# A change to a kernel

A Trainium2 kernel in raw Bass. Each change is traced through the code before it is run; then its result is given, and at the end why.

## The inputs

From the reference program:

~~~python
D_MODEL = 1024
BATCH = 1
SEQ = 2048
DEPTH = 1
DEC_BATCH = 8
DEC_SEQ = 8
PAST_LEN = 2048
PAGE_SIZE = 128
HEAD_DIM = 64
MIX_WIDTH = D_MODEL
A_WIDTH = 3 * MIX_WIDTH // 8
A_HEADS = A_WIDTH // HEAD_DIM
B_WIDTH = 3 * MIX_WIDTH // 8
B_HEADS = B_WIDTH // HEAD_DIM
B_KV_HEADS = B_HEADS // 3
B_KV_WIDTH = B_KV_HEADS * HEAD_DIM
C_WIDTH = MIX_WIDTH - A_WIDTH - B_WIDTH
A_PATTERNS = ((128, 1), (512, 4), (2048, 16))
A_MAX_WINDOW = 2048
B_WINDOW = 128
CONV_WIDTH = 3
FF_DIM = 4 * D_MODEL
NUM_BUCKETS = 32
MAX_DISTANCE = 2048
BLOCK = 128
EPS = 1e-6
SCALE = 1.0 / math.sqrt(HEAD_DIM)
_IN_SIZES = (A_WIDTH, A_WIDTH, A_WIDTH, B_WIDTH, B_KV_WIDTH, B_KV_WIDTH, C_WIDTH, C_WIDTH, C_WIDTH)
IN_WIDTH = sum(_IN_SIZES)
IN_SPLITS = tuple(int(s) for s in np.cumsum(_IN_SIZES)[:-1])
kernel_name = 'hybrid_dilated_swa_conv_decoder_step'
_drawn_inputs = setup_inputs
def setup_inputs(seed: int = 0) -> dict:
    key = jax.random.key(seed)
    ks = jax.random.split(key, 20)
    f32 = jnp.float32
    buf_a = min(A_MAX_WINDOW, PAST_LEN)
    buf_b = min(B_WINDOW, PAST_LEN)
    def nrm(k, shape, s=1.0):
        return s * jax.random.normal(k, shape, f32)
    return {
        'x_prompt': nrm(ks[0], (BATCH, SEQ, D_MODEL)),
        'x_sample': nrm(ks[1], (DEC_BATCH, DEC_SEQ, D_MODEL)),
        'cache_a_k': nrm(ks[2], (DEPTH, DEC_BATCH, buf_a, A_HEADS, HEAD_DIM)),
        'cache_a_v': nrm(ks[3], (DEPTH, DEC_BATCH, buf_a, A_HEADS, HEAD_DIM)),
        'cache_b_k': nrm(ks[4], (DEPTH, DEC_BATCH, buf_b, B_KV_HEADS, HEAD_DIM)),
        'cache_b_v': nrm(ks[5], (DEPTH, DEC_BATCH, buf_b, B_KV_HEADS, HEAD_DIM)),
        'state_conv': nrm(ks[6], (DEPTH, DEC_BATCH, CONV_WIDTH - 1, C_WIDTH)),
        'w_in': nrm(ks[7], (DEPTH, D_MODEL, IN_WIDTH), D_MODEL ** -0.5),
        'w_out': nrm(ks[8], (DEPTH, MIX_WIDTH, D_MODEL), MIX_WIDTH ** -0.5),
        'conv_w': nrm(ks[9], (DEPTH, CONV_WIDTH, C_WIDTH), 0.5),
        'b_sinks': nrm(ks[10], (DEPTH, B_HEADS)),
        'rel_bias': nrm(ks[11], (NUM_BUCKETS, A_HEADS + B_HEADS), 0.5),
        'g_mix_pre': 1.0 + nrm(ks[12], (DEPTH, D_MODEL), 0.1),
        'g_mix_post': 1.0 + nrm(ks[13], (DEPTH, D_MODEL), 0.1),
        'w_up': nrm(ks[14], (DEPTH, D_MODEL, FF_DIM), D_MODEL ** -0.5),
        'w_down': nrm(ks[15], (DEPTH, FF_DIM, D_MODEL), FF_DIM ** -0.5),
        'g_mlp_pre': 1.0 + nrm(ks[16], (DEPTH, D_MODEL), 0.1),
        'g_mlp_post': 1.0 + nrm(ks[17], (DEPTH, D_MODEL), 0.1),
    }
def setup_inputs(seed=0):
    import zlib
    import numpy as np
    out = dict(_drawn_inputs(seed))
    spreads = {}
    factors = {}
    for name, (base, spread) in spreads.items():
        noise = np.random.default_rng([zlib.crc32(name.encode()), seed]).standard_normal(out[name].shape)
        drawn = base * np.exp(spread * noise) if base else spread * noise
        out[name] = __import__('jax').numpy.asarray(drawn.astype(out[name].dtype))
    for name, factor in factors.items():
        out[name] = (out[name] * factor).astype(out[name].dtype)
    return out
~~~

## The kernel

This version passes the check below. Parts that the changes do not touch are left out, as marked.

~~~python
from contextlib import ExitStack
import math
import numpy as np
import concourse.bass as bass
from concourse import mybir
F32 = mybir.dt.float32
F32R = mybir.dt.float32r
ALU = mybir.AluOpType
ACT = mybir.ActivationFunctionType
AX = mybir.AxisListType.X
P = 128
D = 1024
SEQ = 2048
DEC_B, DEC_T = 8, 8
DEC = DEC_B * DEC_T
TOK = SEQ + DEC
TILES = SEQ // P
HD = 64
AH, BH, KVH = 6, 6, 2
# ... lines 20 to 27 left out
DBLK = D // P
FF = 4 * D
EPS = 1e-6
SCALE = HD ** -0.5
# ... lines 32 to 41 left out
class Phase:
# ... lines 43 to 56 left out
    def sem(self, name):
        self.semaphores.append(self.nc.alloc_semaphore(f"{self.name}_{name}"))
# ... lines 59 to 69 left out
        self.phase = ph
# ... lines 71 to 79 left out
    to = out[:, 0:(rows - DEC_T) * width].rearrange("b (x n) -> b x n", x=pieces)
# ... lines 81 to 87 left out
def project(nc, d, handed):
# ... lines 89 to 92 left out
    NG = len(COLS)
# ... lines 94 to 104 left out
    STAGES = ((0, EARLY_TILES), (EARLY_TILES, XT))
# ... lines 106 to 134 left out
    with Phase(nc, "pj", handed.phase) as ph:
# ... lines 136 to 259 left out
        def _(sp):
# ... lines 261 to 292 left out
            def spread_rstd(stage):
                first, last = STAGES[stage]
# ... lines 295 to 341 left out
        def _(pool):
# ... lines 343 to 364 left out
            def sum_weights(n):
# ... lines 366 to 368 left out
                nc.gpsimd.tensor_tensor(at[:, 1, :], at[:, 3, :], at[:, 1, :], ALU.subtract).then_inc(summed, 1)
# ... lines 370 to 372 left out
                nc.gpsimd.tensor_tensor(at[:, 2:4, :], at[:, 2:4, :], at[:, 0:1, :].to_broadcast([P, 2, D // 2]),
                                        ALU.subtract).then_inc(summed, 1)
# ... lines 375 to 388 left out
        def _(pe):
# ... lines 390 to 438 left out
            def turn_rstd(stage):
                first, last = STAGES[stage]
# ... lines 441 to 443 left out
                pe.transpose(rstd_ps(stage)[0:last - first, 0:P], rstd[:, first:last], ident[:, :]).then_inc(rstd_turned, 1)
# ... lines 445 to 489 left out
        def _(act):
# ... lines 491 to 511 left out
            def root(first, last):
                act.wait_ge(act_squared, ACT_SQUARES)
                act.wait_ge(dve_squared, last - ACT_SQUARES)
                nc.scalar.activation(rms[:, first:last], mean[:, first:last], ACT.Sqrt, bias=eps[:]).then_inc(rms_ready, 1)
# ... lines 516 to 534 left out
            def copy_rstd(stage):
                first, last = STAGES[stage]
                act.wait_ge(rstd_turned, stage + 1)
                nc.scalar.copy(rstd_rows[0:last - first, stage, :], rstd_ps(stage)[0:last - first, 0:P]).then_inc(rstd_copied, 1)
# ... lines 539 to 592 left out
        def _(dve):
# ... lines 594 to 598 left out
            nc.vector.tensor_copy(gain[:], acc[3][:, 64:64 + DBLK]).then_inc(gain_ready, 1)
# ... lines 600 to 608 left out
            def invert(stage, first, last):
                dve.wait_ge(rms_ready, stage + 1)
                nc.vector.reciprocal(rstd[:, first:last], rms[:, first:last]).then_inc(rstd_ready, 1)
            def lo_tile(t):
                n = rows_of(t)
                for half in range(2):
# ... lines 615 to 618 left out
                    nc.vector.tensor_tensor(h_lo[at], src[:, :, 0:n], f32(h_hi[at]), ALU.subtract).then_inc(lo_ready, 1)
            def split_lo(i):
                dve.wait_ge(w_hi_ready, i + 1)
                nc.vector.tensor_tensor(w_lo[:, i % 2, :, :], w[:, i % 2, :, :], f32(w_hi[:, i % 2, :, :]),
                                        ALU.subtract).then_inc(w_lo_ready, 1)
# ... lines 624 to 711 left out
def attend(nc, d, keep, early, handed):
# ... lines 713 to 718 left out
        kind, h = HEADS[t]
# ... lines 720 to 724 left out
    JOBS = [(t, "near") if part == 0 else (t, "far") for t in range(len(HEADS))
# ... lines 726 to 728 left out
        kind, h = HEADS[t]
# ... lines 730 to 735 left out
        at = r * GROUPS * P
        return dict(out=4 * g + r, queries=slice(at + g * P, at + (g + 1) * P), keys=slice(at, at + (g + 1) * P), n=(g + 1) * P,
                    values=[4 * b + r for b in range(g + 1)])
    NEAR_UNITS = [[near_tile(2 * i), near_tile(2 * i + 1)] for i in range(TILES // 2)]
    FAR_UNITS = ([[far_tile(0, r) for r in range(4)]] + [[far_tile(1, r), far_tile(1, r + 1)] for r in (0, 2)] +
                 [[far_tile(g, r)] for g in (2, 3) for r in range(4)])
    UNITS = [(j, u) for j in range(len(JOBS)) for u in (NEAR_UNITS if JOBS[j][1] == "near" else FAR_UNITS)]
# ... lines 743 to 761 left out
    STAGES = 3
    with Phase(nc, "at", early.phase) as ph:
# ... lines 764 to 780 left out
        first = ph.sb("first", [P, 1 + BH])
# ... lines 782 to 852 left out
                    to = bass.AP(d["part"].tensor, at, [[PW, P], [P * PW, TILES], [1, VW + 1]])
# ... lines 854 to 856 left out
                        to = bass.AP(d["part"].tensor, g * 4 * P * PW + at, [[RES * PW, P], [PW, RES], [1, VW + 1]])
# ... lines 858 to 899 left out
        def _(pool):
            pool.wait_ge(handed.acc_ready, handed.products)
            nc.gpsimd.memset(v_near[0][:, :, HD:VW], 1.0).then_inc(ones_ready, 1)
            def split(x):
# ... lines 904 to 909 left out
                if what == "q":
# ... lines 911 to 914 left out
                    nc.gpsimd.tensor_tensor(q2[HD:P, t % 2, :], from_raw[HD:P, :], f32(q2[HD:P, t % 2, :]),
                                            ALU.subtract).then_inc(raw_used, 1)
                    pool.wait_ge(raw_used, splits_through(x))
                else:
# ... lines 919 to 923 left out
                    nc.gpsimd.tensor_tensor(k_lo[:, k % 2, :], from_raw, f32(k_hi[:, k % 2, :]),
                                            ALU.subtract).then_inc(raw_used, 1)
# ... lines 926 to 1020 left out
        def _(act):
            act.dma_start(first[:, 1:], d["b_sinks"].partition_broadcast(P)).then_inc(sink_in, 16)
# ... lines 1023 to 1047 left out
        def _(dve):
            nc.vector.memset(first[:, 0:1], -MASKED).then_inc(first_ready, 1)
            dve.wait_ge(sink_in, 16)
            nc.vector.tensor_scalar(first[:, 1:], first[:, 1:], -1.0, None, ALU.mult).then_inc(first_ready, 1)
            def split_start(i):
                x, c = PIECES[i]
                dve.wait_ge(hi_ready, i + 1)
                if x == 0:
                    nc.vector.tensor_tensor(k_lo[:, 0, c], handed.raws[:, 0, c], f32(k_hi[:, 0, c]), ALU.subtract).then_inc(raw_used, 1)
                else:
                    nc.vector.tensor_tensor(q2[HD:P, 0, c], handed.raws[HD:P, 1, c], f32(q2[HD:P, 0, c]), ALU.subtract).then_inc(raw_used, 1)
# ... lines 1059 to 1113 left out
class MergeInputs:
    def __init__(self, ph, handed):
        self.phase, self.ident = ph, handed.ident
# ... lines 1117 to 1120 left out
        self.part = ph.sb("part", [P, PART_SLOTS, NP, PART_W])
# ... lines 1122 to 1144 left out
        cols = tile[:].rearrange("p j c -> p (j c)") if name != "part" else tile[:].rearrange("p s n e -> p (s n e)")
# ... lines 1146 to 1156 left out
    def part_of(self, t):
        if t < PROMPT_TILES:
            flat = self.y[:].rearrange("p j c -> p (j c)")[:, t * NP * PART_W:(t + 1) * NP * PART_W]
            return flat.rearrange("p (n e) -> p n e", e=PART_W)
        return self.part[:, t % PART_SLOTS, :, :]
# ... lines 1162 to 1165 left out
    def mixed(self, g):
        return self.y if g % 2 else self.hx
def load_part(engine, d, m, t):
    if t >= PROMPT_TILES + PART_SLOTS:
        engine.wait_ge(m.merged, 2 * (t - PART_SLOTS + 1))
    engine.dma_start(m.part_of(t), d["part"][t * P:(t + 1) * P, :, :]).then_inc(m.part_sem(t), 16)
def load_conv(engine, d, m, g, j, t0, n):
    to = m.mixed(g)[:, j, AW + BW:AW + BW + 2 * n].rearrange("p (c t) -> p c t", c=2)
    engine.dma_start(to, d["oct"].rearrange("c p t -> p c t")[:, :, t0:t0 + n]).then_inc(m.conv_in[g], 16)
def load_out_weights(engine, d, m, n):
    half, k = divmod(n, 4)
# ... lines 1177 to 1184 left out
def merge_difference(pool, nc, m, t):
# ... lines 1186 to 1191 left out
    nc.gpsimd.tensor_tensor(m.share[:, t, 0:2 * AH].rearrange("p (a h) -> p a h", a=2),
                            m.top[:, t, :].unsqueeze(1).to_broadcast([P, 2, AH]),
                            least[:, 0:2 * AH].rearrange("p (a h) -> p a h", a=2), ALU.subtract).then_inc(m.differed, 1)
# ... lines 1195 to 1211 left out
    share, inverse, part = m.share[:, t, :], m.total[:, t, :], m.part_of(t)
# ... lines 1213 to 1225 left out
def out_and_mlp(nc, d, early):
    SPANS = ((0, 512), (512, 512), (1024, 512), (1536, 576))
    NG = len(SPANS)
    GT = max(n for _, n in SPANS)
    FB = FF // P
    PARTS = 8
    PF = FB // PARTS
    HALF = D // 2
    DF = 2
    PD = DBLK // DF
    OPS = 2 * PD
# ... lines 1237 to 1239 left out
    PAIRS = PROMPT_TILES // 2
    HT = PAIRS * P
    assert NG * PARTS == 4 * DEC_B and MT == ML_TILES and PF == 2 * DF and RAW == 3
    MIX_BLOCKS = (AW + BW) // P
    SAMPLES = MIX_BLOCKS
    LAST = PARTS - 1
    H_AT = (2, 3, 4, 5, 6)
    LEADS = (1, 3)
    assert SPANS[-1][0] + SPANS[-1][1] == TOK and DF * HALF == DBLK * P
    P1, P7, P2, P6, P5, P4, P3 = range(7)
    PRODUCTS = 7
    ONTO = {P2: P1, P3: P5, P4: P7}
    SLOT = (0, 1, 2, 3, 4, 7, 5)
    TOP, LEFT = {P1: 0, P2: DF, P3: DF}, {P1: 0, P2: 0, P3: HALF}
# ... lines 1254 to 1260 stand in the diff
        return 1 if PAIRS <= j < PROMPT_TILES else 0
    def half_of(j, late):
        c = early_half(j) != late
        return slice(c * HALF, (c + 1) * HALF)
    def tiles(g):
        return [(j * P, min(P, SPANS[g][1] - j * P)) for j in range(-(-SPANS[g][1] // P))]
    def has_samples(g):
        return len(tiles(g)) > PROMPT_TILES
    def chunks(g):
        n = SPANS[g][1]
        return [(0, n)] if n <= 512 else [(0, HT), (HT, n - HT)]
    def steps():
        def ops(g):
            return [("op", g, 0, i) for i in range(OPS)]
# ... lines 1275 to 1278 left out
        for step in ops(0):
            yield step
            for k in turns.get(step[3], ()):
                yield "turn", 1, 0, k
        yield "conv", 1, 0, 0
        for step in ops(1):
            yield step
            if 3 <= step[3] < 3 + len(tiles(0)):
                yield "h", 0, 0, step[3] - 3
# ... lines 1288 to 1294 stand in the diff
                for i in range(PRODUCTS):
# ... lines 1296 to 1302 stand in the diff
                            yield "turn", g + 1, 0, k
                        if i == P3:
                            yield "conv", g + 1, 0, 0
                    if part == LAST and g + 1 < NG and i in H_AT[0:len(tiles(g + 1))]:
                        yield "h", g + 1, 0, H_AT.index(i)
    STEPS = list(steps())
    UNITS = [step for step in STEPS if step[0] in ("op", "up", "down")]
    UNIT_OF = {step: n for n, step in enumerate(UNITS)}
    NU = len(UNITS)
    def part_of(step):
        return step[1] * PARTS + step[2]
    def banks_of(step):
        kind, g, part, i = step
        return len(chunks(g)) if kind == "up" else {"turn": 1, "h": 2}.get(kind, 0)
    def sums_of(step):
        kind, g, part, i = step
# ... lines 1319 to 1325 left out
    for step in STEPS:
# ... lines 1327 to 1330 left out
    def sum_at(step, j):
        return FIRST_Q[step] + sums_of(step).index(j)
    BANK, BEFORE = {}, {}
    latest, held = {b: -1 for b in range(Y_BANKS)}, {}
    for step in UNITS:
        kind, g, part, i = step
        for j in sums_of(step):
# ... lines 1338 to 1340 left out
            else:
                bank = min((b for b in latest if b not in held.values()), key=lambda b: latest[b])
                if kind == "down" and i in ONTO.values() and j < PAIRS:
# ... lines 1344 to 1347 left out
    for step in UNITS:
        kind, g, part, i = step
        if kind != "down" and i % 2 == 0:
            LOADS.append((step, (kind, g, part, i + 1)))
        if kind == "down" and i in (P1, P2, P5):
            LOADS.append((step, (kind, g, part, i + 1)))
        if kind == "down" and i == P3:
            LOADS.append((step,))
    for n, load in enumerate(LOADS):
# ... lines 1357 to 1382 stand in the diff
    LAST_RES = len(RES) - MT
    def tile_of(g, j):
# ... lines 1385 to 1398 stand in the diff
        eps = ph.sb("eps", [P, 1])
        gain = ph.sb("gain", [P, D])
        gain_post = ph.sb("gain_post", [P, D])
        gain_pre = ph.sb("gain_pre", [P, D])
        h_hi = ph.sb("h_hi", [P, DBLK, GT], F32R)
        h_lo = ph.sb("h_lo", [P, DBLK, GT], F32R)
        ident, raw, raw_in = early.ident, early.raw, early.raw_in
        w_hi = ph.sb("w_hi", [P, SPLIT, DBLK * P], F32R)
        w_lo = ph.sb("w_lo", [P, SPLIT, DBLK * P], F32R)
        a = ph.sb("a", [P, 2, 2, HT])
        with nc.sbuf_tensor("ml_a_hi_raw", [P, DBLK, GT + DEC], F32) as a_hi_raw:
            pass
        a_hi = ph.sb("a_hi", [P, DBLK, GT + DEC], F32R)
        with nc.sbuf_tensor("ml_a_lo_raw", [P, DBLK, GT - DEC], F32) as a_raw:
            pass
        a_lo = ph.sb("a_lo", [P, DBLK, GT - DEC], F32R)
# ... lines 1415 to 1440 left out
        a_summed = ph.sem("a_summed")
# ... lines 1442 to 1448 left out
        y_added = ph.sem("y_added")
# ... lines 1450 to 1476 left out
        mixed = early.mixed
        y = mixed(NG - 1)
        spare = mixed(NG - 2)
        kept_raw = a_raw[:, KEPT, :]
# ... lines 1481 to 1498 left out
        def wait_hidden(engine, step):
            engine.wait_ge(hidden_done, up_banks(step))
# ... lines 1501 to 1504 left out
        def wait_used(engine, n):
            step = UNITS[n]
            if step[0] == "up":
                engine.wait_ge(filled, FIRST_X[step] + banks_of(step))
            elif sums_of(step):
                engine.wait_ge(y_done, FIRST_Q[step] + len(sums_of(step)))
# ... lines 1511 to 1517 stand in the diff
                engine.wait_ge(w_lo_by_dve, DVE_LOS[n])
            else:
                engine.wait_ge(w_lo_ready, n + 1 - DVE_LOS[n])
# ... lines 1521 to 1525 left out
        def raw_of(n):
            step = UNITS[n]
            load = LOAD_OF[step]
            at, second = raw[:, load % RAW, :], LOADS[load].index(step)
            if step[0] == "up":
                return at.rearrange("p (k m) -> p k m", m=2 * P)[:, :, second * P:(second + 1) * P]
            return at.rearrange("p (k c) -> p k c", c=HALF)[:, second * DF:(second + 1) * DF, :]
        def split_of(part, n):
            return part[:, n % SPLIT, :].rearrange("p (k m) -> p k m", m=P if UNITS[n][0] == "up" else HALF)
# ... lines 1535 to 1537 left out
        def load_res(engine, what, g, j):
            u = RES.index((what, g, j))
            t0, m = tiles(g)[j]
            row = SPANS[g][0] + t0
            if u >= LAST_RES + 2:
                engine.wait_ge(res_used, u - 1 - PART_SLOTS)
            elif u >= 2:
                engine.wait_ge(res_used, u - 1)
            if what == "x":
                frm = xs if row == SEQ else xp[row:row + m, :]
            else:
                c = tile_of(g, j)
                engine.wait_ge(x1_out[c % 4], 16 * (c // 4 + 1))
                frm = d["x1"][row:row + m, :]
            engine.dma_start(res[0:m, u % 2, :], frm).then_inc(res_in[u % 2], 16)
        def store_y(engine, g, j):
            t0, m = tiles(g)[j]
            row = SPANS[g][0] + t0
            engine.wait_ge(res_used, RES.index(("x1", g, j)) + 1)
            engine.dma_start(y_s if row == SEQ else y_p[row:row + m, :], mixed(g)[0:m, j, :]).then_inc(y_out, 16)
# ... lines 1558 to 1587 left out
        def _(sp):
            def load_raw(load):
# ... lines 1590 to 1592 left out
                if kind == "up":
                    sp.dma_start(to.rearrange("p (k m) -> p k m", m=2 * P), up_v[(part * PF + i) // 2]).then_inc(landed, 16)
# ... lines 1595 to 1620 left out
            for place in range(2, 2 + PART_SLOTS):
# ... lines 1622 to 1625 left out
                sp.dma_start(closing_res(place), d["x1"][row:row + m, :]).then_inc(ahead_in[place - 2], 16)
# ... lines 1627 to 1637 left out
        def _(pool):
# ... lines 1639 to 1642 left out
            def add_residual(what, g, j):
                u, m = RES.index((what, g, j)), tiles(g)[j][1]
                at = mixed(g)[0:m, j, :]
                pool.wait_ge(scaled, u + 1)
                pool.wait_ge(res_in[u % 2], 16 * (u // 2 + 1))
                nc.gpsimd.tensor_tensor(at, at, res[0:m, u % 2, :], ALU.add).then_inc(res_used, 1)
            def split_lo(n):
# ... lines 1650 to 1652 left out
                nc.gpsimd.tensor_tensor(split_of(w_lo, n), raw_of(n), f32(split_of(w_hi, n)),
                                        ALU.subtract).then_inc(w_lo_ready, 1)
            def low(at, his, slot, frm):
                pool.wait_ge(a_hi_done, 7 * at + his)
                nc.gpsimd.tensor_tensor(a_lo[:, slot, :], frm, f32(a_hi[:, slot, 0:2 * HT]), ALU.subtract).then_inc(a_lo_done, 1)
            def low_samples(part, stage):
                first, last = ((0, 2), (2, 6))[stage]
                pool.wait_ge(sample_hi, 2 * part + stage + 1)
                nc.gpsimd.tensor_tensor(a_hi[:, first:last, GT:], sample_raw[:, first:last, :], f32(a_hi[:, first:last, GT - DEC:GT]),
                                        ALU.subtract).then_inc(sample_lo, 1)
# ... lines 1663 to 1669 left out
            def gain_second(place):
# ... lines 1671 to 1675 left out
                else:
                    pool.wait_ge(y_added, whole_sum(j) + 1)
# ... lines 1678 to 1680 left out
            for n in range(NU):
                step = UNITS[n]
                kind, g, part, i = step
                at = part_of(step)
                split_lo(n + AHEAD)
                if kind == "up" and i == DF and has_samples(g):
# ... lines 1687 to 1699 stand in the diff
                if step in (("op", 0, 0, 1), ("op", 0, 0, 2)):
                    merge_denominators(pool, nc, early, MERGED_EARLY + step[3] - 1)
                    combine(MERGED_EARLY + step[3] - 1)
                if merge_at(step, 4) is not None:
# ... lines 1704 to 1714 left out
        def _(pe):
# ... lines 1716 to 1758 left out
            def product_op(n):
# ... lines 1760 to 1770 left out
                for j, (t0, m) in enumerate(tiles(g)):
                    q = sum_at(("op", g, part, half * PD + PD - 1), j)
                    if k0 == 0 and BEFORE[q] >= 0:
                        pe.wait_ge(y_added, BEFORE[q] + 1)
# ... lines 1775 to 1803 left out
            def product_samples(step, q, hi, lo):
                both, out = y_ps[BANK[q]][0:2 * DEC, :], y_ps[BANK[q]][0:DEC, :]
                first = SAMPLE_SLOT[step[3]]
# ... lines 1807 to 1810 left out
            def product_down(n):
# ... lines 1812 to 1816 left out
                for j in sums_of(step):
                    q = sum_at(step, j)
                    pe.wait_ge(y_added, BEFORE[q] + 1)
# ... lines 1820 to 1846 left out
        def _(act):
# ... lines 1848 to 1866 left out
            def hi_conv(g):
# ... lines 1868 to 1870 left out
                for c in range(2):
                    col = AW + BW + c * P
                    to = halves(g)[0][:, MIX_BLOCKS + c, 0:PROMPT_TILES * P].rearrange("p (j t) -> p j t", t=P)
                    nc.scalar.copy(to, mixed(g)[:, 0:PROMPT_TILES, col:col + P]).then_inc(conv_hi, 1)
# ... lines 1875 to 1885 left out
            def relu(step):
                kind, g, part, i = step
                at = part_of(step)
                if i == 0 and at:
                    act.wait_ge(a_summed, 4 * at)
# ... lines 1891 to 1912 left out
            def high(slot, frm):
                nc.scalar.copy(a_hi[:, slot, 0:2 * HT], frm).then_inc(a_hi_done, 1)
            def high_samples(part, stage):
                first, last = ((0, 2), (2, 6))[stage]
                nc.scalar.copy(a_hi[:, first:last, GT - DEC:GT], sample_raw[:, first:last, :]).then_inc(sample_hi, 1)
            def rms_of(which, g, j, src):
                v, m = NORMS.index((which, g, j)), tiles(g)[j][1]
                act.wait_ge(squared, v)
                nc.scalar.activation(square[0:m, :], src, ACT.Square, scale=D ** -0.5,
                                     accum_out=sumsq[0:m, v:v + 1]).then_inc(squared, 1)
                act.wait_ge(squared, v + 1)
                nc.scalar.activation(rms[0:m, v:v + 1], sumsq[0:m, v:v + 1], ACT.Sqrt, bias=eps[0:m, :]).then_inc(rms_ready, 1)
            def store_x1(g, j):
                c, (t0, m) = tile_of(g, j), tiles(g)[j]
# ... lines 1927 to 1959 stand in the diff
                kind, g, part, i = step
                at = part_of(step)
                if step == ("turn", 0, 0, 2):
# ... lines 1963 to 1972 left out
                else:
                    split_hi(n + AHEAD)
                    if kind == "up":
                        if i == DF:
                            act.wait_ge(y_done, FIRST_Q[step])
                            wait_hidden(act, ("up", g, part, DF - 1))
                            high(SLOT[P1], a[:, 0, :, :].rearrange("p f t -> p (f t)"))
                            if has_samples(g):
                                high_samples(part, 0)
                            act.wait_ge(a_summed, 4 * at + 1)
                            high(SLOT[P7], a_raw[:, SLOT[P7], :])
                        if i == PF - 1 and has_samples(g):
                            act.wait_ge(sample_lo, 2 * part + 1)
                            nc.scalar.activation(a_hi[:, 6:8, GT - DEC:], f32(a_hi[:, 0:2, GT - DEC:]), ACT.Copy,
# ... lines 1987 to 1995 stand in the diff
                        act.wait_ge(a_summed, 4 * at + 3)
                        high(SLOT[P6], a_raw[:, SLOT[P6], :])
                    if kind == "down" and i == P7:
                        high(SLOT[P5], a_raw[:, SLOT[P5], :])
                        high(SLOT[P4], a_raw[:, SLOT[P4], :])
                    if kind == "down" and i == P2:
                        act.wait_ge(a_summed, 4 * at + 4)
                        high(SLOT[P3], a_raw[:, SLOT[P3], :])
# ... lines 2004 to 2006 left out
                    if kind == "op" and i == PD:
                        load_res(act, "x", g, 0)
                        load_res(act, "x", g, 1)
                    if kind != "up":
                        norms(step)
# ... lines 2012 to 2023 stand in the diff
                                act.wait_ge(early.rows_out, 16 * (DEC_B // 2))
                                act.dma_start(mixed(g + 1)[0:DEC, PROMPT_TILES, 0:AW + BW], d["mix"]).then_inc(mix_in, 16)
                    if kind == "up" and i == PF - 1 and part % 2 == 0:
# ... lines 2027 to 2031 left out
            for place, j in enumerate(CLOSING_ORDER):
# ... lines 2033 to 2036 left out
                else:
                    act.wait_ge(y_added, (closing_sum(P2, j) if j < PAIRS else closing_sum(P5, j - PAIRS)) + 1)
# ... lines 2039 to 2041 left out
            for place, j in enumerate(CLOSING_ORDER):
# ... lines 2043 to 2046 left out
                else:
                    act.wait_ge(y_added, whole_sum(j) + 1)
# ... lines 2049 to 2058 left out
        def _(dve):
            nc.vector.memset(eps[:], EPS).then_inc(eps_ready, 1)
            done = {"steps": 0, "lower": 0}
            def lo_mix(step):
# ... lines 2063 to 2066 left out
                if k == SAMPLES:
                    nc.vector.tensor_tensor(a_hi[:, 0:MIX_BLOCKS, GT:], src[:, 0:MIX_BLOCKS * DEC].rearrange("p (k m) -> p k m", m=DEC),
                                            f32(a_hi[:, 0:MIX_BLOCKS, GT - DEC:GT]), ALU.subtract).then_inc(emptied, 1)
                else:
                    hi, lo = (part[:, k, 0:PROMPT_TILES * P] for part in halves(g))
                    nc.vector.tensor_tensor(lo, src[:, :], f32(hi), ALU.subtract).then_inc(emptied, 1)
            def lo_conv(g):
                hi, lo = halves(g)
                for c in range(2):
# ... lines 2076 to 2078 left out
                    nc.vector.tensor_tensor(lo[at].rearrange("p (j t) -> p j t", t=P), mixed(g)[:, 0:PROMPT_TILES, col:col + P],
                                            f32(hi[at]).rearrange("p (j t) -> p j t", t=P), ALU.subtract).then_inc(conv_lo, 1)
                if has_samples(g):
                    dve.wait_ge(conv_hi, convs_through(g))
                    frm = mixed(g)[:, PROMPT_TILES, AW + BW:AW + BW + 2 * DEC].rearrange("p (c t) -> p c t", c=2)
                    nc.vector.tensor_tensor(a_hi[:, MIX_BLOCKS:, GT:], frm, f32(a_hi[:, MIX_BLOCKS:, GT - DEC:GT]),
                                            ALU.subtract).then_inc(conv_lo, 1)
            def lo_h(step):
                kind, g, part, j = step
                t0, n = tiles(g)[j]
                for half in range(2):
# ... lines 2090 to 2093 left out
                    nc.vector.tensor_tensor(h_lo[at], src, f32(h_hi[at]), ALU.subtract).then_inc(emptied, 1)
            def a_sum(to, one, other, op):
                nc.vector.tensor_tensor(to, one, other, op).then_inc(a_summed, 1)
            def first_sums(step):
                kind, g, part, i = step
                wait_hidden(dve, ("up", g, part, DF - 1))
                a_sum(a_raw[:, SLOT[P7], :].rearrange("p (f t) -> p f t", t=HT), a[:, 0, :, :], a[:, 1, :, :], ALU.subtract)
            def second_sums(step):
                kind, g, part, i = step
                at = part_of(step)
# ... lines 2104 to 2116 stand in the diff
            def split_lo(n):
                if n >= NU or not lo_by_dve(n):
                    return
                dve.wait_ge(w_hi_ready, n + 1)
                nc.vector.tensor_tensor(split_of(w_lo, n), raw_of(n), f32(split_of(w_hi, n)), ALU.subtract).then_inc(w_lo_by_dve, 1)
# ... lines 2122 to 2125 left out
            def add_op(step):
                kind, g, part, i = step
                half = i // PD
                for j in range(len(tiles(g))):
                    m = tiles(g)[j][1]
                    q = sum_at(step, j)
                    to, src = mixed(g)[0:m, j, half * HALF:(half + 1) * HALF], y_ps[BANK[q]]
# ... lines 2133 to 2135 left out
                    if m == DEC:
                        dve.wait_ge(y_added, q)
                        lowered(src[m:2 * m, :])
                        nc.vector.tensor_tensor(to, src[0:m, :], lower[:], ALU.add).then_inc(y_added, 1)
                    else:
                        nc.vector.tensor_copy(to, src[:, :]).then_inc(y_added, 1)
            def add_sum(to, src, fresh):
                if fresh:
                    nc.vector.tensor_copy(to, src).then_inc(y_added, 1)
                else:
                    nc.vector.tensor_tensor(to, src, to, ALU.add).then_inc(y_added, 1)
# ... lines 2147 to 2168 left out
            def share(g):
                dve.wait_ge(y_added, FIRST_Q[("up", g + 1, 0, 0)])
# ... lines 2171 to 2174 left out
            def samples_done(late):
                at = y[:, PROMPT_TILES, half_of(PROMPT_TILES, late)]
                dve.wait_ge(y_added, closing_sum(P3 if late else P2, PROMPT_TILES) + 1)
# ... lines 2178 to 2183 left out
            def scale(which, g, j, to, frm, by):
                v, m = NORMS.index((which, g, j)), tiles(g)[j][1]
# ... lines 2186 to 2188 left out
            def first_norm(g, j):
                m = tiles(g)[j][1]
                at = mixed(g)[0:m, j, :]
                if g == 0 and j == 0:
                    dve.wait_ge(gain_in, 32)
                scale("post", g, j, at, at, gain_post).then_inc(scaled, 1)
            def second_norm(g, j):
                c, m = tile_of(g, j), tiles(g)[j][1]
# ... lines 2197 to 2219 stand in the diff
                dve.wait_ge(first_squared, place + 1)
                nc.vector.tensor_scalar(part, part, EPS, None, ALU.add).then_inc(first_eps, 1)
            def finish_last(place):
# ... lines 2223 to 2225 left out
                first, second = half_of(j, False), half_of(j, True)
# ... lines 2227 to 2231 left out
                nc.vector.scalar_tensor_tensor(y[0:m, j, first], y[0:m, j, first], rstd[0:m, v:v + 1], kept[:, first],
# ... lines 2233 to 2235 left out
            def close():
# ... lines 2237 to 2241 left out
                dve.wait_ge(y_added, closing_sum(P6, 1) + 1)
# ... lines 2243 to 2267 left out
            for step in STEPS:
# ... lines 2269 to 2276 left out
                else:
# ... lines 2278 to 2284 left out
                    if kind == "up":
                        if g and part == 0 and i == 0:
                            share(g - 1)
                        if i == DF:
                            first_sums(step)
                            low(at, 1, SLOT[P1], a[:, 0, :, :].rearrange("p f t -> p (f t)"))
                            low(at, 2, SLOT[P7], a_raw[:, SLOT[P7], :])
                        norms(step)
                        if i == PF - 1:
                            second_sums(step)
                    elif kind == "op" and sums_of(step):
                        add_op(step)
                    elif kind == "down" and not closing:
# ... lines 2298 to 2305 stand in the diff
                        merge_lowest(dve, nc, early, MERGED_EARLY)
                        merge_lowest(dve, nc, early, MERGED_EARLY + 1)
                    if step in (("op", 0, 0, 1), ("op", 0, 0, 2)):
                        merge_invert(dve, nc, early, MERGED_EARLY + i - 1)
                    if kind != "up":
                        norms(step)
# ... lines 2312 to 2318 left out
QH = DEC_T * AH
# ... lines 2320 to 2344 left out
    tiles = to[:, 0:KT * AW].rearrange("p (t c) -> p t c", c=AW)
# ... lines 2346 to 2383 left out
    half = slice((h % 2) * HD, (h % 2) * HD + HD)
# ... lines 2385 to 2400 left out
def decode(nc, d, keep, early):
# ... lines 2402 to 2404 left out
    CHUNKS = 4
# ... lines 2406 to 2412 left out
    with Phase(nc, "de", early.phase) as ph:
# ... lines 2414 to 2419 left out
        low = ph.sb("low", [QH, 2, CHUNKS])
# ... lines 2421 to 2603 left out
        def _(act):
# ... lines 2605 to 2612 left out
            def exp(b):
# ... lines 2614 to 2623 left out
                nc.scalar.activation(row, row, ACT.Exp, bias=low[:, s, 3:4], scale=-1.0, accum_out=total[LEFT, s, 1:2]).then_inc(exped, 1)
# ... lines 2625 to 2658 left out
        def _(dve):
            def add_bias(b, i):
# ... lines 2661 to 2667 left out
                nc.vector.tensor_tensor_reduce(prob[:, s, c0:c0 + m], s_ps[CHUNK_BANK[i]][side, 0:m], keep.bias[side, c0:c0 + m], -1.0,
                                               start, ALU.add, ALU.min, low[:, s, i:i + 1]).then_inc(biased, 1)
            def lowest(b):
                dve.wait_ge(biased, CHUNKS * b + 4)
                nc.vector.tensor_reduce(least[:, b % 2:b % 2 + 1], low[:, b % 2, 0:3], AX, ALU.min).then_inc(least_ready, 1)
# ... lines 2673 to 2772 left out
~~~

## The check

Each version is built for the chip and then run in the instruction-level simulator with its race detector on. The run must end, and the outputs must be finite and agree with the reference within bounds. A version can fail by a data race, a semaphore race, a deadlock, NaN or inf, wrong values, a read of memory that it has not written, or a refusal by the build. The simulator fills memory that was never written with NaN and refuses most reads of bytes that still belong to an earlier tile.

## Change 1, to the kernel above

~~~diff
--- before.py
+++ after.py
@@ -1254,7 +1254,7 @@
     SUM = {P6: 0, P7: 1, P4: 2, P5: 3}
     KEPT = 6
     SAMPLE_SLOT = {P1: 0, P2: 2, P3: 4, P7: 6}
-    LO_BY_DVE = (P7, P6, P3)
+    LO_BY_DVE, LO_BY_DVE_LAST = (P7, P6, P3), (P6,)
     BY_DVE, BY_POOL = (P1, P7, P2, P6, P5), (P4, P3)
     CLOSING_ORDER = (2, 3, 4, 0, 1)
     def early_half(j):
@@ -1288,7 +1288,7 @@
         turns = {P6: (0, 1), P4: (2, 3), P3: (4, 5)}
         for g in range(NG):
             for part in range(PARTS):
-                if part == LAST - 1 and g in (1, 2):
+                if part == LAST - 2 and g in (1, 2):
                     yield from ops(g + 1)
                 for i in range(DF if part else 0, PF):
                     yield "up", g, part, i
@@ -1296,7 +1296,7 @@
                     yield "down", g, part, i
                     if part < LAST and i in LEADS:
                         yield "up", g, part + 1, LEADS.index(i)
-                    if part == LAST - 2 and g in (1, 2):
+                    if part == LAST - 3 and g in (1, 2):
                         if i == P2 and has_samples(g + 1):
                             yield "turn", g + 1, 0, SAMPLES
                         for k in turns.get(i, ()):
@@ -1357,26 +1357,41 @@
         LOAD_OF.update({step: n for step in load})
         parts = len(load) if load[0][0] == "down" else 1
         LANDED.append(16 * parts + (LANDED[n - RAW] if n >= RAW else 0))
-    SLOTS = (("up", 0, 2), ("up", 0, 3), ("up", 1, 0), ("down", 0, P5), ("up", 1, 2), ("up", 1, 3), ("down", 1, P7))
-    def slot_unit(g, first, s):
-        kind, part, i = SLOTS[s]
-        return kind, g, first + part, i
-    def chain_unit(g, s):
-        if g == 0:
-            return "op", 1, 0, s
-        return slot_unit(g - 1, 0 if g == 1 else LAST - 1, s)
-    CHAIN = {chain_unit(g, s): (g, s) for g in range(NG) for s in range(len(tiles(g)) + 2)}
-    FINISH = {slot_unit(g + 1, 0, j): (g, j) for g in range(NG - 1) for j in range(len(tiles(g)) + 1)}
-    assert not set(FINISH) & set(CHAIN)
-    def finishes(step):
-        return step in FINISH and FINISH[step][1] < len(tiles(FINISH[step][0]))
+    POST = (("up", 0, 2), ("up", 0, 3), ("up", 1, 0), ("up", 1, 1), ("down", 0, P3))
+    FIRST = (("up", 0, 3), ("up", 1, 0), ("up", 1, 1), ("up", 1, 3), ("up", 2, 0))
+    ADD = (("up", 1, 0), ("down", 0, P5), ("up", 1, 2), ("up", 2, 0), ("down", 1, P5))
+    PRE = (("down", 0, P6), ("down", 0, P3), ("up", 1, 3), ("down", 1, P6), ("down", 1, P3))
+    SECOND = (("up", 1, 1), ("up", 1, 3), ("up", 2, 0), ("up", 2, 1), ("up", 2, 3))
+    END = (("up", 0, 1), ("up", 0, 1), ("up", 0, 2), ("up", 0, 3))
+    SCALE = (("up", 0, 2), ("up", 0, 3), ("up", 0, 3), ("up", 1, 0))
+    END_ADD = (("up", 0, 3), ("up", 1, 0), ("up", 1, 0), ("down", 0, P5))
+    OUT = (("down", 0, P7), ("down", 0, P2), ("down", 0, P6), ("down", 0, P4))
+    def placed(places, late):
+        found = {}
+        for g in range(1, NG):
+            for j in range(len(tiles(g))):
+                kind, part, i = places[j]
+                first = 0 if g == 1 else LAST - 2
+                found.setdefault((kind, g - 1, first + part, i), []).append((g, j))
+        for j in range(len(tiles(0))):
+            found.setdefault(("op", 1, 0, j + late), []).append((0, j))
+        return found
+    def placed_end(places):
+        found = {}
+        for g in range(NG - 1):
+            for j, (kind, part, i) in enumerate(places):
+                found.setdefault((kind, g + 1, part, i), []).append((g, j))
+        return found
+    POST_AT, FIRST_AT, ADD_AT = placed(POST, 0), placed(FIRST, 0), placed(ADD, 0)
+    PRE_AT, SECOND_AT = placed(PRE, 1), placed(SECOND, 2)
+    END_AT, SCALE_AT, END_ADD_AT, OUT_AT = placed_end(END), placed_end(SCALE), placed_end(END_ADD), placed_end(OUT)
     def merge_at(step, phase):
         kind, g, part, i = step
-        if kind != "up" or g not in (1, 2) or part // 2 not in (1, 2):
+        if kind != "up" or g not in (1, 2) or not 1 <= part <= 4:
             return None
         for half in range(2):
-            if PF * (part % 2) + i == 3 * half + phase:
-                return 4 * (g + 1) + 2 * (part // 2 - 1) + half
+            if PF * ((part - 1) % 2) + i == 3 * half + phase:
+                return 4 * (g + 1) + 2 * ((part - 1) // 2) + half
         return None
     RES = [(what, g, j) for what, g in (("x", 0), ("x", 1), ("x1", 0), ("x", 2), ("x1", 1), ("x", 3), ("x1", 2), ("x1", 3))
            for j in (CLOSING_ORDER if (what, g) == ("x1", NG - 1) else range(len(tiles(g))))]
@@ -1385,14 +1400,9 @@
         return sum(len(tiles(y)) for y in range(g)) + j
     NORMS = []
     for step in UNITS:
-        if step in CHAIN:
-            g, s = CHAIN[step]
-            if s < len(tiles(g)):
-                NORMS.append(("post", g, s))
-            if 0 < s <= len(tiles(g)):
-                NORMS.append(("pre", g, s - 1))
-        if finishes(step):
-            NORMS.append(("end", *FINISH[step]))
+        NORMS += [("post", g, j) for g, j in POST_AT.get(step, ())]
+        NORMS += [("pre", g, j) for g, j in PRE_AT.get(step, ())]
+        NORMS += [("end", g, j) for g, j in END_AT.get(step, ())]
     NORMS += [("end", NG - 1, j) for j in CLOSING_ORDER]
     NV = len(NORMS)
     with Phase(nc, "ml", early.phase) as ph:
@@ -1511,7 +1521,8 @@
             else:
                 engine.wait_ge(down_used, FIRST_USED[step] + 1)
         def lo_by_dve(n):
-            return UNITS[n][0] == "down" and UNITS[n][3] in LO_BY_DVE
+            kind, g, part, i = UNITS[n]
+            return kind == "down" and i in (LO_BY_DVE_LAST if part == LAST else LO_BY_DVE)
         DVE_LOS = [sum(lo_by_dve(m) for m in range(n + 1)) for n in range(NU)]
         def wait_lo(engine, n):
             if lo_by_dve(n):
@@ -1687,13 +1698,14 @@
                     low_samples(part, 0)
                 if kind == "down" and i == P1 and has_samples(g):
                     low_samples(part, 1)
+                if kind == "down" and i == P7:
+                    low(at, 6, SLOT[P4], a_raw[:, SLOT[P4], :])
                 if kind == "down" and i == P2:
-                    low(at, 6, SLOT[P4], a_raw[:, SLOT[P4], :])
                     low(at, 7, SLOT[P3], a_raw[:, SLOT[P3], :])
-                if step in CHAIN and CHAIN[step][1] < len(tiles(CHAIN[step][0])):
-                    add_residual("x", *CHAIN[step])
-                if finishes(step):
-                    add_residual("x1", *FINISH[step])
+                for owner, tile in ADD_AT.get(step, ()):
+                    add_residual("x", owner, tile)
+                for owner, tile in END_ADD_AT.get(step, ()):
+                    add_residual("x1", owner, tile)
                 if step == ("op", 0, 0, 0):
                     merge_difference(pool, nc, early, MERGED_EARLY)
                     merge_difference(pool, nc, early, MERGED_EARLY + 1)
@@ -1927,33 +1939,25 @@
                 row = SPANS[g][0] + t0
                 act.wait_ge(res_used, RES.index(("x", g, j)) + 1)
                 act.dma_start(d["x1"][row:row + m, :], mixed(g)[0:m, j, :]).then_inc(x1_out[c % 4], 16)
-            def chain(g, s):
-                n = len(tiles(g))
-                if 1 <= s <= n:
-                    store_x1(g, s - 1)
-                if 1 <= s < n - 1:
-                    load_res(act, "x", g, s + 1)
-                if s < n:
-                    act.wait_ge(y_added, sum_at(("op", g, 0, OPS - 1), s) + 1)
-                    rms_of("post", g, s, mixed(g)[0:tiles(g)[s][1], s, :])
-                if 1 <= s <= n:
-                    rms_of("pre", g, s - 1, mixed(g)[0:tiles(g)[s - 1][1], s - 1, :])
-            def finish(g, j):
-                n = len(tiles(g))
-                if j == 0:
-                    load_res(act, "x1", g, 0)
-                if j + 1 < n:
-                    load_res(act, "x1", g, j + 1)
-                if j < n:
+            def norms(step):
+                for g, j in POST_AT.get(step, ()):
+                    act.wait_ge(y_added, sum_at(("op", g, 0, OPS - 1), j) + 1)
+                    rms_of("post", g, j, mixed(g)[0:tiles(g)[j][1], j, :])
+                for g, j in PRE_AT.get(step, ()):
+                    store_x1(g, j)
+                    if j + 2 < len(tiles(g)):
+                        load_res(act, "x", g, j + 2)
+                    rms_of("pre", g, j, mixed(g)[0:tiles(g)[j][1], j, :])
+                if step[0] == "up" and step[1] and step[2:] == (0, 0):
+                    load_res(act, "x1", step[1] - 1, 0)
+                    load_res(act, "x1", step[1] - 1, 1)
+                for g, j in END_AT.get(step, ()):
                     act.wait_ge(shared_added, PROMPT_TILES * g + j + 1)
                     rms_of("end", g, j, mixed(g)[0:tiles(g)[j][1], j, :])
-                if 0 < j <= n:
-                    store_y(act, g, j - 1)
-            def norms(step):
-                if step in CHAIN:
-                    chain(*CHAIN[step])
-                if step in FINISH:
-                    finish(*FINISH[step])
+                for g, j in OUT_AT.get(step, ()):
+                    store_y(act, g, j)
+                    if j + 2 < len(tiles(g)):
+                        load_res(act, "x1", g, j + 2)
             act.wait_ge(eps_ready, 1)
             n = 0
             for step in STEPS:
@@ -1987,9 +1991,10 @@
                                                  scale=-1.0).then_inc(sample_negated, 1)
                         norms(step)
                         relu(step)
+                        if i == PF - 1:
+                            wait_hidden(act, step)
+                            high(SLOT[P2], kept_raw)
                     if kind == "down" and i == P1:
-                        wait_hidden(act, ("up", g, part, PF - 1))
-                        high(SLOT[P2], kept_raw)
                         if has_samples(g):
                             act.wait_ge(sample_summed, part + 1)
                             high_samples(part, 1)
@@ -2012,12 +2017,12 @@
                     if merge_at(step, 1) is not None:
                         merge_shares(act, nc, early, merge_at(step, 1))
                     if g in (1, 2):
-                        if kind == "up" and part == 1 and i == PF - 1:
+                        if kind == "up" and part == 0 and i == PF - 1:
                             load_part(act, d, early, 4 * (g + 1))
                             load_part(act, d, early, 4 * (g + 1) + 1)
-                        if kind == "down" and part == 3 and i in (P7, P6):
+                        if kind == "down" and part == 2 and i in (P7, P6):
                             load_part(act, d, early, 4 * (g + 1) + 2 + (i == P6))
-                        if kind == "down" and part == 3 and i == P3:
+                        if kind == "down" and part == 2 and i == P3:
                             wait_outs(act, g + 1)
                             load_convs(act, g + 1)
                             if has_samples(g + 1):
@@ -2104,13 +2109,17 @@
                 by_f = [a_raw[:, s, :].rearrange("p (f t) -> p f t", t=HT) for s in range(DBLK)]
                 wait_hidden(dve, step)
                 a_sum(by_f[SLOT[P5]], a[:, 1, :, :], by_f[SLOT[P4]], ALU.add)
+                low(at, 3, SLOT[P2], kept_raw)
                 dve.wait_ge(a_summed, 4 * at + 2)
                 a_sum(by_f[SLOT[P6]], by_f[SLOT[P5]], a[:, 0, :, :], ALU.subtract)
-                dve.wait_ge(a_summed, 4 * at + 3)
-                a_sum(by_f[SLOT[P3]], by_f[KEPT], by_f[SLOT[P6]], ALU.subtract)
                 if has_samples(g):
                     nc.vector.tensor_tensor(sample_raw[:, 4:6, :], sample_raw[:, 0:2, :], sample_raw[:, 2:4, :],
                                             ALU.add).then_inc(sample_summed, 1)
+            def third_sum(step):
+                at = part_of(step)
+                by_f = [a_raw[:, s, :].rearrange("p (f t) -> p f t", t=HT) for s in range(DBLK)]
+                dve.wait_ge(a_summed, 4 * at + 3)
+                a_sum(by_f[SLOT[P3]], by_f[KEPT], by_f[SLOT[P6]], ALU.subtract)
             def low(at, his, slot, frm):
                 dve.wait_ge(a_hi_done, 7 * at + his)
                 nc.vector.tensor_tensor(a_lo[:, slot, :], frm, f32(a_hi[:, slot, 0:2 * HT]), ALU.subtract).then_inc(a_lo_by_dve, 1)
@@ -2197,23 +2206,19 @@
                 dve.wait_ge(x1_out[c % 4], 16 * (c // 4 + 1))
                 at = mixed(g)[0:m, j, :]
                 scale("pre", g, j, at, at, gain_pre).then_inc(h_ready, 1)
-            def chain(g, s):
-                n = len(tiles(g))
-                if s < n:
-                    first_norm(g, s)
-                if s >= 2:
-                    second_norm(g, s - 2)
             def finish(g, j):
                 m = tiles(g)[j][1]
                 at = mixed(g)[0:m, j, :]
                 scale("end", g, j, at, at, gain).then_inc(scaled, 1)
             def norms(step):
-                if step in CHAIN:
-                    chain(*CHAIN[step])
-                if finishes(step):
-                    if FINISH[step] == (0, 0):
+                for g, j in FIRST_AT.get(step, ()):
+                    first_norm(g, j)
+                for g, j in SECOND_AT.get(step, ()):
+                    second_norm(g, j)
+                for g, j in SCALE_AT.get(step, ()):
+                    if (g, j) == (0, 0):
                         dve.wait_ge(const_in, 16)
-                    finish(*FINISH[step])
+                    finish(g, j)
             def add_eps(place):
                 j = CLOSING_ORDER[place]
                 part = first_sum[0:tiles(NG - 1)[j][1], j:j + 1]
@@ -2298,8 +2303,9 @@
                         for j in sums_of(step):
                             add_down(step, j)
                         if i == P1:
-                            low(at, 3, SLOT[P2], kept_raw)
+                            third_sum(step)
                             low(at, 4, SLOT[P6], a_raw[:, SLOT[P6], :])
+                        if i == P7:
                             low(at, 5, SLOT[P5], a_raw[:, SLOT[P5], :])
                     n += 1
                     if step == ("op", 0, 0, 0):
~~~

### Trace

1. The diff, hunk by hunk.
- `LO_BY_DVE_LAST = (P6,)`: in the last part of each group, the w_lo splits for P7 and P3 move to Pool.
- `ops(g+1)` moves from part 6 to part 5; turns move from the down steps of part 5 to those of part 4.
- `SLOTS`/`CHAIN`/`FINISH` become tables POST, FIRST, ADD, PRE, SECOND, END, SCALE, END_ADD, OUT. `merge_at` moves to parts 1..4. `NORMS` is rebuilt.
- `lo_by_dve` reads part.
- Pool: the P4 low moves to step P7, and residual adds follow ADD_AT and END_ADD_AT.
- ACT: new `norms`; `high(SLOT[P2], kept_raw)` moves to up PF-1; part and conv loads come one part earlier.
- DVE: the P2 low moves into `second_sums`, `third_sum` runs at down P1, and the P5 low runs at down P7. New `norms`.

2. Numbers. PF=4, DF=2, LAST=7, OPS=8, HT=256. Down order is P1, P7, P2, P6, P5, P4, P3. With LEADS (1, 3), a part runs: up2, up3, P1, P7, next up0, P2, P6, next up1, P5, P4, P3.

3. Is the `a_hi_done` order kept? ACT issues P1, P7 (up2), P2 (up3), P6 (down P1), P5, P4 (P7), P3 (P2): counts 1 to 7. Consumers wait 7*at+1,2,3,4,5 on DVE and 6,7 on Pool, matching `BY_DVE` and `BY_POOL`. The match is exact.

4. Can the early `high(SLOT[P2])` overwrite a_hi slot 2 while PE still reads it for part-1 or for the ops? At up2, ACT executes `act.wait_ge(y_done, FIRST_Q[step])`, which covers every earlier sum: all downs of part-1, and in part 5 the ops placed before up2. The DVE write to a_lo slot 2 follows `a_hi_done`, itself behind that wait. Closed for both.

5. a_raw and a_lo are allocated over the same place. Low P2 reads KEPT (slot 6) and writes slot 2. `third_sum` reads KEPT and raw slot 3 and writes slot 5; low P6 overwrites slot 3 only afterwards on DVE. The P5 low overwrites slot 4, last read raw by the P6 sum, and ACT waited for `4*at+3` before increments 4 to 7. Pool's P4 low overwrites slot 7, read by the P5 sum; the same wait precedes increment 6. P3's high waits `4*at+4`. The slot 3 overwrite rests on issue order on DVE; the others are ordered.

6. Can the next part overwrite `a` or KEPT too soon? `relu` at next up0 waits `a_summed` 4*(part+1), reached only with `third_sum` at down P1, which is before P7 and next up0. Low P2 precedes that sum on DVE, whose queue is strict FIFO by the Trainium skill's TensorE page. `third_sum` needs no later ACT step, so there is no cycle.

7. Waits inside up3. ACT does norms, relu, `wait_hidden`, high P2. DVE does norms, P5 sum, low P2. At up(1,3), ACT PRE tile 2 stores x1 after Pool's add at up(1,2), which needs DVE FIRST tile 2 at up(1,1). Each prerequisite of that store is an earlier step.

8. Norms, group 1 onward. Tile 0: POST up0.2, FIRST up0.3, ADD up1.0, PRE P6, SECOND up1.1. Tile 2: POST up1.0, FIRST up1.1, ADD up1.2, PRE up1.3, SECOND up2.0. Tile 4: POST down0.P3, FIRST up2.0, ADD down1.P5, PRE down1.P3, SECOND up2.3. From `first`=5, the last is up(7,3), before the `h` steps in down 7. ACT iterates POST, PRE, END as `NORMS` does, so `squared` indices agree. Group 0 keeps op s, s+1 and s+2; SECOND tile 3 at op 5 precedes h after op 6.

9. Does `scaled` follow RES order? Indices: x0 0-3, x1 4-7, end0 8-11, x2 12-15, end1 16-19, x3 20-24, end2 25-28, then closing. SCALE runs at parts 0 and 1 of the next group, FIRST for later groups at parts 5 to 7. No interleaving, so Pool's `scaled, u+1` matches.

10. Res slots. PRE tile 0 loads tile 2, waiting `res_used` for tile 0. OUT tile 0 at P7 loads end tile 2 (u=10, wait 9). Pool adds end tiles 1 and 2 at next up0, after P7. OUT tile 1 at P2 stores and loads tile 3; Pool adds it at P5, and OUT tile 3 is at P4. ACT at P2 waits Pool at up(1,0), whose adds need `scaled` and `res_in` from earlier steps. No cycle. Loads at up(g,0,0) have u=8,9 and need `res_used` 7,8, the last x adds of group 0. At op PD of g=1, u=4,5 need 3,4: Pool's adds at ops 2 and 3, earlier than op 4.

11. Semaphores `x1_out[c % 4]`: tile 4 of g=3 is c=16, sharing with c=12. Its store follows ADD, which follows FIRST tile 4 at up2.0, after SECOND tile 0's wait for c=12 at up1.1. Ordered.

12. Merges. part=1, i=0 gives the first tile (8 for g=1); loads occur at up(g,0,3), earlier. Tile +2 starts at up(3,0); its load is at down 2 P7, directly before. Phase 4 for +0 and +1 falls at up(2,0) and up(2,3), before those loads, which wait `merged`. Tile +3 ends at up(4,3), before the part-4 turns. Output stores are issued by down0.P4, before up(2,0), where phase 4 falls; any wait inside `combine` is left out. Convs at part 2 P3 run after `wait_outs`.

13. w_lo counts: `DVE_LOS` and `wait_lo` derive from the new `lo_by_dve`, so both semaphores' totals follow. Pool's own skip test stands in lines left out.

14. Final part of g=3: `third_sum` and the P5 low sit under `kind == "down" and not closing`. Does `closing` exclude P1 or P7? Its definition is left out, as is part of `close()`. The printed pre-change lows for P2, P6 and P5 stood in this branch at P1 and are also needed by the last part. If P7 alone were excluded, the P5 low would be missing and PE would hang. Nothing printed establishes it.

15. Samples: the sample sum loses only the `4*at+3` wait, which guards P6's raw sum, not sample_raw; `wait_hidden` remains.

16. Weighing: the riskiest new access is the early a_hi/a_lo slot 2 write, closed by the up2 `y_done` wait. The remaining exposure is a hang from `closing` covering P7. The printed lines order everything else but slot 3, which rests on issue order on DVE alone, and the forecast is a pass.

Verdict before the run: it passes the check (chance of passing: 77 in 100).

### Result

The version passed the check. It also gave the right result on a Trainium2 chip.

## Why change 1 passed

A near version read memory that it had not written, or went out of bounds:

~~~text
RuntimeError: Attempt to read data for sbuf tensor ml_a_lo_raw (id: 80) accessed memory that's potentially conflicting with
  - ml_a_lo (line 54, 
~~~

From that version to this one:

~~~diff
--- before.py
+++ after.py
@@ -2304,8 +2304,8 @@
                             add_down(step, j)
                         if i == P1:
+                            third_sum(step)
                             low(at, 4, SLOT[P6], a_raw[:, SLOT[P6], :])
                         if i == P7:
                             low(at, 5, SLOT[P5], a_raw[:, SLOT[P5], :])
-                            third_sum(step)
                     n += 1
                     if step == ("op", 0, 0, 0):
~~~

`a_lo` is allocated over the bytes of `a_raw`, so each low product overwrites a raw slot. Splitting out `third_sum` puts this at risk: it reads `by_f[SLOT[P6]]`, slot 3, and `by_f[KEPT]`, slot 6, and `low(at, 4, SLOT[P6], a_raw[:, SLOT[P6], :])` writes `a_lo` slot 3.

At down P1 the code issues `third_sum(step)` first and that low second. Both run on DVE, whose queue the Trainium skill's TensorE page calls strict FIFO, so the sum is issued before the low; no wait of the low covers the sum. The low also waits `a_hi_done` for `7 * at + 4`, which ACT raises after its own raw read of slot 3.

The near version issued the low at P1 and `third_sum` at P7. The sum then read slot 3 through `ml_a_lo_raw` after `ml_a_lo` had taken the bytes. The message names exactly these two tensors, and the moved call is the only difference. Slot 3 is the place: the sum reads slots 3 and 6, and no entry of `SLOT` is 6, so no low product writes slot 6. The rule on aliased bytes comes from the message. The chip run of this version was right; a chip run of the near version was not run, but there the P3 sum would use the low product of P6 in place of its raw sum.

In the kernel before the change, `second_sums` formed the P3 sum at up PF-1, before the P1 lows.

The trace in hindsight. Step 5 decided it: "`third_sum` reads KEPT and raw slot 3 and writes slot 5; low P6 overwrites slot 3 only afterwards on DVE." Step 16 ranked the slot 2 write as riskier, though the near version failed by the issue order that step 5 traced.

Step 10's "the last x adds of group 0" holds only for group 0's units: `res_used` 7 and 8 mean RES 6 and 7, which are `("x", 1, 2)` and `("x", 1, 3)`, group 1's tiles, added during those units. Its "Loads at up(g,0,0) have u=8,9" is true for g=1 alone; for g=2 and g=3 they are 16, 17 and 25, 26. The wait still holds. Step 5 is false in saying that slot 4 is "last read raw by the P6 sum": ACT's `high(SLOT[P5], a_raw[:, SLOT[P5], :])` reads it later, at down P7, and the P5 low is ordered after that read by its wait for `7 * at + 5`.

Steps 12, 13 and 14 rested on left-out lines: waits inside `combine`, Pool's skip test, and `closing`. The pass settles that none of them breaks this version; step 14's fear of a hang did not come true.

To carry over. When a sum is moved to a later step in a kernel whose result buffer is allocated over its raw buffer, list every raw slot the sum reads and check that it is ordered before the low product that overwrites each slot.
